# A change to a kernel

A Trainium2 kernel in raw Bass. Each change is traced through the code before it is run; then its result is given, and at the end why.

## The inputs

From the reference program:

~~~python
D_MODEL = 1024
BATCH = 1
SEQ = 256
DEPTH = 2
HEAD_DIM = D_MODEL // 8
DILATED_CONFIGS = ((128, 1), (512, 4), (2048, 16))
N_GROUPS = len(DILATED_CONFIGS)
N_SLOT_HEADS = 4
N_ATTN_HEADS = N_GROUPS * N_SLOT_HEADS
QKV_WIDTH = 3 * N_ATTN_HEADS * HEAD_DIM
ATTN_WIDTH = N_SLOT_HEADS * HEAD_DIM
N_MEM = 256
N_MEM_HEADS = 4
MEM_WIDTH = N_MEM_HEADS * HEAD_DIM
N_FOURIER_GROUPS = 4
FOURIER_GROUP_DIM = HEAD_DIM
FOURIER_WIDTH = N_FOURIER_GROUPS * FOURIER_GROUP_DIM
MIX_WIDTH = ATTN_WIDTH + MEM_WIDTH
D_FF = ((8 * D_MODEL // 3 + 255) // 256) * 256
N_EXPERTS = 8
TOP_K = 2
D_FF_EXPERT = 7 * D_MODEL // 2
ALPHA = (2.0 * DEPTH) ** 0.25
BETA = (8.0 * DEPTH) ** -0.25
LN_EPS = 1e-5
NEG_INF = -1e30
N_EVEN = (DEPTH + 1) // 2
N_ODD = DEPTH // 2
kernel_name = "hybrid_dilated_fourier_memory_moe_encoder"
~~~

The reference program's inputs, by name, type and shape:

~~~text
x: float32 [1, 256, 1024]
mem: float32 [1, 256, 1024]
a_w_in: float32 [1, 1024, 5120]
a_w_mem_kv: float32 [1, 1024, 1024]
a_w_out: float32 [1, 1024, 1024]
a_ln1_g: float32 [1, 1024]
a_ln1_b: float32 [1, 1024]
a_ffn_gate: float32 [1, 1024, 2816]
a_ffn_up: float32 [1, 1024, 2816]
a_ffn_down: float32 [1, 2816, 1024]
a_ln2_g: float32 [1, 1024]
a_ln2_b: float32 [1, 1024]
b_w_in: float32 [1, 1024, 1024]
b_fourier_g: float32 [1, 4, 128]
b_w_mem_kv: float32 [1, 1024, 1024]
b_w_out: float32 [1, 1024, 1024]
b_ln1_g: float32 [1, 1024]
b_ln1_b: float32 [1, 1024]
b_router_w: float32 [1, 1024, 8]
b_router_b: float32 [1, 8]
b_moe_gate: float32 [1, 8, 1024, 3584]
b_moe_up: float32 [1, 8, 1024, 3584]
b_moe_down: float32 [1, 8, 3584, 1024]
b_ln2_g: float32 [1, 1024]
b_ln2_b: float32 [1, 1024]
~~~

## The kernel

This version passes the check below. Parts that the changes do not touch are left out, as marked.

~~~python
import concourse.bass as bass
from concourse import mybir
from contextlib import ExitStack
def hybrid_encoder(nc, t):
    f32, f32r, i32 = mybir.dt.float32, mybir.dt.float32r, mybir.dt.int32
    ALU, ACT, AX = mybir.AluOpType, mybir.ActivationFunctionType, mybir.AxisListType
    P = 128
    _, S, D = t["x"].shape
    TT = S // P
    KC = D // P
    NM = t["mem"].shape[1]
    HD = D // 8
    NS = 4
    NG = 3
    AW = NS * HD
    FF = t["a_ffn_gate"].shape[2]
    NE, FE = t["b_moe_gate"].shape[1], t["b_moe_gate"].shape[3]
    PW = 512
    UNIT = 2048
    SCALE = float(HD) ** -0.5
    DEPTH = 2
    ALPHA = (2.0 * DEPTH) ** 0.25
    EPS = 1e-5
    NH = NG * NS
    assert (P, TT, KC, NM, AW) == (128, 2, 8, S, PW)
    PANEL = KC * PW // UNIT
    PROJ = t["a_w_in"].shape[2] // PW
    U_MEM_A = 0
    U_MEM_B = U_MEM_A + 2 * PANEL
    U_IN_A = U_MEM_B + 2 * PANEL
    U_OUT_A = U_IN_A + PROJ * PANEL
    U_FFN = U_OUT_A + 2 * PANEL
    FULL = FF // PW
    REST = FF - FULL * PW
    assert KC * REST == UNIT
    U_FFN_DOWN = U_FFN + FULL * 2 * PANEL + 2
    FCH = FF // P
    U_IN_B = U_FFN_DOWN + FCH // 2
    U_OUT_B = U_IN_B + 2 * PANEL
    U_MOE = U_OUT_B + 2 * PANEL
    STEPS = FE // PW
    STEP_U = 6
    EXP_U = STEPS * STEP_U
    PASS_U = NE * EXP_U
    R = 6
    RD = 3
    CAP = P
    ctx = ExitStack()
    with ctx:
        base = (nc.sbuf_base + 31) // 32 * 32
        SLOT = UNIT * 4
        def at(name, shape, dt, off):
            return nc.alloc_sbuf_tensor_at(name, shape, dt, offset=base + off)
        RAW = at("RAW", [P, R, UNIT], f32, 0)
        HI = at("HI", [P, R, UNIT], f32r, R * SLOT)
        EXT = (R + RD) * SLOT
        EXT2 = EXT + RD * SLOT
        LOD = at("LOD", [P, RD, UNIT], f32r, EXT2)
        LOE = at("LOE", [P, RD, UNIT], f32r, EXT2 + RD * SLOT)
        REST0 = EXT2 + 2 * RD * SLOT
        EXTB = EXT2 + RD * SLOT
        QKT = at("QKT", [P, 2 * NH, S], f32, EXT)
        V = at("V", [P, TT, NG * AW], f32, EXTB)
        TAIL = EXTB + TT * NG * AW * 4
        STG = at("STG", [P, 2, TT, PW], f32, TAIL)
        PT = at("PT", [P, 8, P], f32, TAIL)
        MASK = at("MASK", [P, TT, PW], f32, TAIL + 8192)
        HTH = at("HTH", [P, FCH, S], f32r, EXT)
        HTL = at("HTL", [P, FCH, S], f32r, EXTB)
        UF = at("UF", [P, TT, PW], f32, EXT)
        DFTP = at("DFTP", [P, TT, 2 * S], f32, EXT + 4096)
        DFTC = at("DFTC", [P, 2, P], f32, EXT + 8192)
        FA = at("FA", [P, NS, 2 * S], f32, EXT + 9216)
        FG = at("FG", [P, AW], f32, EXT + 17408)
        STGB = at("STGB", [P, TT, PW], f32, EXTB + 2 * SLOT)
        PTB = at("PTB", [P, 4, P], f32, EXTB + 2 * SLOT + 4096)
        X = at("X", [P, TT, D], f32, REST0)
        XTH = at("XTH", [P, KC, S], f32r, REST0 + 8192)
        XTL = at("XTL", [P, KC, S], f32r, REST0 + 16384)
        MIXH = at("MIXH", [P, KC, S], f32r, REST0 + 8192)
        MIXL = at("MIXL", [P, KC, S], f32r, REST0 + 16384)
        M0 = REST0 + 24576
        MEMX = at("MEMX", [P, TT, D], f32, RD * 0 + EXT)
        MTH = at("MTH", [P, KC, S], f32r, M0)
        MTL = at("MTL", [P, KC, S], f32r, M0 + 8192)
        PR = at("PR", [P, 2, TT, PW], f32, M0)
        LNG = at("LNG", [P, D], f32, M0)
        LNB = at("LNB", [P, D], f32, M0 + 4096)
        SIG = at("SIG", [P, TT, PW], f32, M0 + 8192)
        HB = at("HB", [P, TT, PW], f32, M0 + 12288)
        M1 = M0 + 16384
        QMT = at("QMT", [P, NS, S], f32, M1)
        KMT = [at("KMT0", [P, NS, S], f32, M1 + 4096), at("KMT1", [P, NS, S], f32, M1 + 8192)]
        VM = [at("VM0", [P, TT, PW], f32, M1 + 12288), at("VM1", [P, TT, PW], f32, M1 + 16384)]
        C0 = M1 + 20480
        IDN = at("IDN", [P, P], f32, C0)
        SM = at("SM", [P, 152], f32, C0 + 512)
        C1 = C0 + 512 + 608
        XG = at("XG", [P, TT, D], f32, REST0 + 8192)
        XEH = at("XEH", [P, KC, CAP], f32r, M0)
        XEL = at("XEL", [P, KC, CAP], f32r, M0 + 4096)
        ESIG = at("ESIG", [P, PW], f32, M0 + 8192)
        EH = at("EH", [P, PW], f32, M0 + 10240)
        EHTH = at("EHTH", [P, PW // P, CAP], f32r, M0 + 12288)
        EHTL = at("EHTL", [P, PW // P, CAP], f32r, M0 + 14336)
        YH = at("YH", [P, D], f32r, M1)
        YL = at("YL", [P, D], f32r, M1 + 4096)
        Y = at("Y", [P, D], f32, M1)
        CURS = at("CURS", [P, TT, CAP], f32r, M1 + 8192)
        CURT = at("CURT", [P, TT, P], f32r, M1 + 9216)
        IOT = at("IOT", [P, P], f32, C1)
        TRI = at("TRI", [P, 2 * P], f32, C1 + 512)
        RTH = at("RTH", [P, KC, S], f32r, REST0 + 16384)
        RTL = at("RTL", [P, KC, S], f32r, M0 + 8192)
        RW = at("RW", [P, KC, NE], f32, C1 + 1536)
        RWP = at("RWP", [P, KC, P], f32r, M1 + 4096)
        LT = at("LT", [2 * NE, S], f32, M1 + 8192)
        RB = at("RB", [P, NE], f32, C1 + 1792)
        RC = at("RC", [P, TT, NE, NE], f32, M1 + 1024)
        RC2 = at("RC2", [P, TT, NE, NE], f32, M1 + 1536)
        RC3 = at("RC3", [P, TT, NE, NE], f32, M1 + 2048)
        LOWM = at("LOWM", [P, NE, NE], f32, C1 + 1824)
        RS = at("RS", [P, 8, TT, NE], f32, M1 + 2816)
        POSC = at("POSC", [P, TT, 2, NE + 1], f32, M1 + 11776)
        CURC = at("CURC", [P, TT, 2], f32, M1 + 11936)
        CNT = at("CNT", [1, 8], f32, M1 + 11968)
        NP_ = at("NP_", [1, 8], i32, M1 + 12000)
        CG = at("CG", [P, 1], f32, M1 + 12064)
        EARLY = [at("EARLY0", [P, UNIT], f32, M1 + 12288), at("EARLY1", [P, UNIT], f32, REST0 + 16384)]
        LNG4 = at("LNG4", [P, D], f32, REST0 + 16384)
        LNB4 = at("LNB4", [P, D], f32, REST0 + 20480)
        MX, NMX, SUM, RSUM = SM[:, 0:2], SM[:, 2:4], SM[:, 4:6], SM[:, 6:8]
        MXB, NMXB, SUMB, RSUMB = SM[:, 8:10], SM[:, 10:12], SM[:, 12:14], SM[:, 14:16]
        BN = SM[:, 16:64].rearrange("p (t s) -> p t s", t=2)
        MV = SM[:, 64:68].rearrange("p (t s) -> p t s", t=2)
        VE, RSTD = SM[:, 68:70], SM[:, 70:72]
        FBN = SM[:, 72:120].rearrange("p (g s) -> p g s", g=8)
        FMV = SM[:, 120:136].rearrange("p (g s) -> p g s", g=8)
        FVE, FRS = SM[:, 136:144], SM[:, 144:152]
        PS = ctx.enter_context(nc.psum_tensor("PS", [P, 8, PW], f32))
        def sem(name):
            return ctx.enter_context(nc.semaphore(name))
        raw_in = [sem(f"raw_in{i}") for i in range(R)]
        early_in = [sem("early_in0"), sem("early_in1")]
        hi_done = sem("hi_done")
        lo_done = sem("lo_done")
        used = sem("used")
# ... lines 148 to 167 left out
        gat_done, xeh_done, xel_done = sem("gat_done"), sem("xeh_done"), sem("xel_done")
# ... lines 169 to 175 left out
        def rows(w, k0, k1, c0, cn):
            return w[k0 * P:k1 * P, bass.ds(c0, cn)].rearrange("(c p) n -> p c n", p=P)
        def panel_units(w, c0):
            return [rows(w, 4 * h, 4 * h + 4, c0, PW) for h in range(PANEL)]
        def out_units(w):
            return [rows(w, 4 * h, 4 * h + 4, n * PW, PW) for h in range(2) for n in range(2)]
# ... lines 182 to 197 left out
        assert len(dense_units) == U_MOE
        def expert_unit(kind, e, p, h):
            if kind == "down":
                w = t["b_moe_down"][0, e, bass.ds(p * PW + h * 2 * P, 2 * P), :]
                return w.rearrange("(c p) n -> p c n", p=P)
            w = t["b_moe_gate" if kind == "gate" else "b_moe_up"]
            return w[0, e, 4 * h * P:(4 * h + 4) * P, bass.ds(p * PW, PW)].rearrange("(c p) n -> p c n", p=P)
        GATE_UP = [("gate", 0), ("gate", 1), ("up", 0), ("up", 1)]
        DOWN = [("down", 0), ("down", 1)]
        def slot_of(o):
            return (U_MOE + o) % R, (U_MOE + o) // R + 1
        EARLY_U = EXP_U - 2
        EARLY_E = 1
        def split_slot(o):
            return (o + RD) % R
        def lo_slot(s):
            return LOD[:, s] if s < RD else LOE[:, s - RD]
        F_MEM, F_X = 0, 4
        F_K = 8
        F_X1 = F_K + 2 * 9
        F_H = F_X1 + 4
        F_X2 = F_H + 2 * (FULL + 1)
        F_QB = F_X2 + 4
        F_X3 = F_QB + 2
        TH = {F_MEM: 0, F_X: 4, F_X1: 8, F_H: 12, F_X2: 12 + 2 * (FULL + 1), F_X3: 16 + 2 * (FULL + 1)}
        def fbank(f):
            return PS[:, 4 + f % 4]
        def fill_view(f, dst):
            c, w = dst.shape[1], dst.shape[2]
            return fbank(f)[:, 0:c * w].rearrange("p (c w) -> p c w", w=w)
        KPAN = {0: (0, KMT[0]), 2: (1, KMT[1])}
# ... lines 229 to 231 left out
        PAN_OUT_A, PAN_B, PAN_OUT_B = 14, 14, 16
        JOBS = [("slot", h, h) for h in range(NS)] + [("mem0", h, NS + h) for h in range(NS)]
        JOBS += [("mem1", h, NS + h) for h in range(NS)]
        JOBS_A, JOBS_B = range(0, 2 * NS), range(2 * NS, 3 * NS)
        def width(j):
            return PW if JOBS[j][0] == "slot" else S
        def blocks(j):
            out = [(tt, kt * P) for kt in range(TT) for tt in range(TT)]
            if JOBS[j][0] == "slot":
                out += [(tt, grp * P) for grp in (2, 3) for tt in range(TT)]
            return out
        def score_bank(j, tt):
            if j in JOBS_A:
                return PS[:, 2 * (j % 2) + tt, 0:width(j)]
            return PS[:, 4 + j % 2, tt * S:(tt + 1) * S]
        def scores_of(j):
            if j in JOBS_A:
                return PS[:, 2 * (j % 2):2 * (j % 2) + 2, 0:width(j)]
            return PS[:, 4 + j % 2].rearrange("p (t s) -> p t s", t=TT)
        def prob_blocks(j):
            if j in JOBS_A:
                return PS[:, 4:6].rearrange("p b n -> p (b n)")[:, 0:len(blocks(j)) * P]
            return PS[:, 6]
        def prob_sbuf(j):
            return (PT if j in JOBS_A else PTB)[:, 0:len(blocks(j)), :].rearrange("p b n -> p (b n)")
        O_FOURIER = 2 * NS
        def o_index(j):
            return j if j < O_FOURIER else j + NS
        def out_bank(i):
            if i < O_FOURIER:
                return PS[:, 6 + i % 2, 0:S]
            if i < O_FOURIER + NS:
                return PS[:, i - O_FOURIER, 0:S]
            return PS[:, 7, 0:S]
        def half_bank(half, tt):
            return half * 2 + tt
        @block.sync
        def _(sp):
            sp.dma_start(IDN[:, :], t["c_ident"]).then_inc(idn_in, 16)
            for u, src in enumerate(dense_units):
                if u == 1:
# ... lines 273 to 275 left out
                elif u == 2:
                    sp.dma_start(X[:, :, :], t["x"][0].rearrange("(p t) d -> p t d", t=TT)).then_inc(x_in, 16)
                if u >= R:
                    sp.wait_ge(lo_done, u - R + 1)
                c = src.shape[1]
                sp.dma_start(RAW[:, u % R].rearrange("p (c n) -> p c n", c=c), src).then_inc(raw_in[u % R], 16)
            def load(ub, kind, e, p, h, o):
                sp.wait_ge(lo_done, ub + (o - R + 1))
                s, _turn = slot_of(o)
                c = 2 if kind == "down" else 4
                sp.dma_start(RAW[:, s].rearrange("p (c n) -> p c n", c=c),
                             expert_unit(kind, e, p, h)).then_inc(raw_in[s], 16)
            def early(h):
                src = expert_unit("down", EARLY_E, STEPS - 1, h)
                sp.dma_start(EARLY[h][:, :].rearrange("p (c n) -> p c n", c=2), src).then_inc(early_in[h], 16)
            def expert(q, e):
                ub = q * PASS_U + e * EXP_U + U_MOE
                for i, (kind, h) in enumerate(GATE_UP):
                    load(ub, kind, e, 0, h, i)
                def panel(p, prev, up, early_buffers=False):
                    for i, (kind, h) in enumerate(GATE_UP):
                        load(up, kind, e, p, h, 4 + i)
                    load(up, "down", e, prev, 0, 8)
                    if early_buffers:
                        sp.wait_ge(o_done, 4 * NS)
                        early(0)
                    load(up, "down", e, prev, 1, 9)
                    if early_buffers:
                        sp.wait_ge(lg_done, 1)
                        early(1)
                first = 1
                if q == 0 and isinstance(e, int) and e == 0:
                    panel(1, 0, ub, True)
                    first = 2
                with sp.Fori(first, STEPS) as p:
                    panel(p, p - 1, ub + (p - 1) * STEP_U)
                if not (q == 0 and isinstance(e, int) and e == EARLY_E):
                    for i, (kind, h) in enumerate(DOWN):
                        load(ub, kind, e, STEPS - 1, h, EARLY_U + i)
            expert(0, 0)
            expert(0, EARLY_E)
            with sp.Fori(EARLY_E + 1, NE) as e:
                expert(0, e)
            sp.wait_ge(route_done, 1)
            n_pass = sp.value_load(NP_[0:1, 0:1], min_val=1, max_val=2)
            with sp.If(n_pass > 1):
                with sp.Fori(0, NE) as e:
                    expert(1, e)
            sp.wait_ge(lo_done, U_MOE + (EARLY_E + 1) * EXP_U)
            sp.dma_start(LNG4[:, :], t["b_ln2_g"][0].partition_broadcast(P)).then_inc(ln4_in, 16)
            sp.dma_start(LNB4[:, :], t["b_ln2_b"][0].partition_broadcast(P)).then_inc(ln4_in, 16)
            for tt in range(TT):
                sp.wait_ge(x_done, 6 + tt + 1)
                sp.dma_start(t["out"][0].rearrange("(p t) d -> p t d", t=TT)[:, tt, :], X[:, tt, :]).then_inc(out_done, 16)
            sp.wait_ge(out_done, 16 * TT)
        @block.gpsimd
        def _(gp):
            gp.wait_ge(used, 4)
            gp.dma_start(MASK[:, :, :], t["c_mask"]).then_inc(mask_in, 16)
            norms = [("a_ln1_g", "a_ln1_b", ol_done, 2 * NS),
# ... lines 336 to 354 left out
        def _(act):
            def hi(u):
                act.wait_ge(raw_in[u % R], 16 * (u // R + 1))
                if u >= RD:
                    act.wait_ge(used, u - RD + 1)
                nc.scalar.activation(HI[:, u % RD], RAW[:, u % R], ACT.Copy).then_inc(hi_done, 1)
            def hi_fill(f, dst):
                act.wait_ge(tp_done, f + 1)
                nc.scalar.activation(dst, fill_view(f, dst), ACT.Copy).then_inc(th_done, 1)
            def hi_fills(f0, dst, js=range(2 * TT)):
                for j in js:
                    tt, k = divmod(j, 2)
                    hi_fill(f0 + j, dst[:, 4 * k:4 * k + 4, tt * P:(tt + 1) * P])
            def panel_out(n, dst, lo_bank):
                u = 2 * n if n < PAN_B else U_IN_B + 2 * (n - PAN_B)
                act.wait_ge(used, u + PANEL)
                if n in KPAN and KPAN[n][0] >= 2:
                    act.wait_ge(tp_done, F_K + 2 * (KPAN[n][0] - 1))
                nc.scalar.activation(dst, PS[:, lo_bank:lo_bank + 2], ACT.Copy).then_inc(pan_free, 1)
            def exps(j):
                act.wait_ge(mx_done, j + 1)
                b, w = j % 2, width(j)
                nmx, total = (NMX, SUM) if b == 0 else (NMXB, SUMB)
                for tt in range(TT):
                    nc.scalar.activation(PR[:, b, tt, 0:w], PR[:, b, tt, 0:w], ACT.Exp, bias=nmx[:, tt:tt + 1],
                                         scale=SCALE, accum_out=total[:, tt:tt + 1]).then_inc(ex_done, 1)
            def probs_t(j):
                act.wait_ge(ptp_done, j + 1)
                if j > 0:
                    act.wait_ge(o_done, o_index(j - 1) + 1)
                nc.scalar.activation(prob_sbuf(j), prob_blocks(j), ACT.Copy).then_inc(pt_done, 1)
            def job_hi(j):
                mix_hi(o_index(j), JOBS[j][2])
            def mix_hi(i, chunk):
                act.wait_ge(o_done, i + 1)
                nc.scalar.activation(MIXH[:, chunk, :], out_bank(i), ACT.Copy).then_inc(oh_done, 1)
            def deviation(k, tt):
                act.wait_ge(var_done, TT * k + tt + 1)
                nc.scalar.activation(RSTD[:, tt:tt + 1], VE[:, tt:tt + 1], ACT.Sqrt).then_inc(sd_done, 1)
            def hi_first(o):
                s, turn = slot_of(o)
                act.wait_ge(raw_in[s], turn * 16)
                nc.scalar.activation(HI[:, split_slot(o)], RAW[:, s], ACT.Copy).then_inc(hi_done, 1)
# ... lines 398 to 430 left out
            def sigmoids(p, w):
                act.wait_ge(used, U_FFN + 4 * p + (2 if p < FULL else 1))
                if p > 0:
                    act.wait_ge(h_done, p)
                for tt in range(TT):
                    nc.scalar.activation(SIG[:, tt, 0:w], PS[:, tt, 0:w], ACT.Sigmoid).then_inc(sig_done, 1)
            def hidden_hi(p, c):
                for tt in range(TT):
                    hi_fill(F_H + 2 * p + tt, HTH[:, 4 * p:4 * p + c, tt * P:(tt + 1) * P])
# ... lines 440 to 490 left out
            deviation(2, 0)
            act.wait_ge(used, U_MOE)
            hi_fills(F_X3, RTH, range(0, 2))
            deviation(2, 1)
# ... lines 495 to 500 left out
            nc.scalar.activation(X[:, :, :], XG[:, :, :], ACT.Copy, scale=ALPHA).then_inc(xs_done, 1)
            def hi_expert(ub, turns, o, all_turns=False):
                s, turn = slot_of(o)
                if not all_turns and o % R >= EARLY_U % R:
                    turn -= 1
                act.wait_ge(raw_in[s], (turns + turn) * 16)
                act.wait_ge(used, ub + (o - R + 1))
                nc.scalar.activation(HI[:, split_slot(o)], RAW[:, s], ACT.Copy).then_inc(hi_done, 1)
            def hi_early(h):
                act.wait_ge(early_in[h], 16)
                act.wait_ge(used, U_MOE + EARLY_E * EXP_U + EARLY_U + (h - R + 1))
                nc.scalar.activation(HI[:, split_slot(EARLY_U + h)], EARLY[h][:, :], ACT.Copy).then_inc(hi_done, 1)
            def gathered_hi(gb):
                for k in range(2):
                    act.wait_ge(gat_done, gb + k + 1)
                    nc.scalar.activation(XEH[:, 4 * k:4 * k + 4, :].rearrange("p c s -> p (c s)"), PS[:, 5 + k],
                                         ACT.Copy).then_inc(xeh_done, 1)
            def y_hi():
                for half in range(2):
                    nc.scalar.activation(YH[:, half * PW:(half + 1) * PW], PS[:, 2 + half], ACT.Copy,
                                         scale=CG[:, 0:1]).then_inc(yh_done, 1)
            def expert(q, e, back=None, all_turns=False, early=False):
                ub = q * PASS_U + e * EXP_U + U_MOE
                te = q * (PASS_U // R) + e * (EXP_U // R)
                st = q * NE * STEPS + e * STEPS
                def sigmoid(u, step, o):
                    act.wait_ge(used, u + (o + 1))
                    nc.scalar.activation(ESIG[:, :], PS[:, 0], ACT.Sigmoid).then_inc(esig_done, 1)
                def hidden_hi_e(step):
                    act.wait_ge(et_done, step + 1)
                    nc.scalar.activation(EHTH[:, :, :].rearrange("p c s -> p (c s)"), PS[:, 4],
                                         ACT.Copy).then_inc(eth_done, 1)
                if back is not None:
                    hi_expert(ub, te, 0, all_turns)
                    hi_expert(ub, te, 1, all_turns)
                    act.wait_ge(used, ub)
                    y_hi()
                    hi_expert(ub, te, 2, all_turns)
                    hi_expert(ub, te, 3, all_turns)
                    hi_expert(ub, te, 4, all_turns)
                if back is None:
                    hi_expert(ub, te, 6, all_turns)
                sigmoid(ub, st, 1)
                for o in ((7, 8) if back is None else (5, 6, 7, 8)):
                    hi_expert(ub, te, o, all_turns)
                hidden_hi_e(st)
                sigmoid(ub, st + 1, 5)
                act.wait_ge(ct_done, q * NE + e + 1)
                nc.scalar.activation(CURT[:, :, :].rearrange("p t s -> p (t s)"), PS[:, 5, 0:2 * P],
                                     ACT.Copy).then_inc(ctt_done, 1)
                nc.scalar.activation(CG[:, :], PS[:, 5, 2 * P:2 * P + 1], ACT.Copy).then_inc(ctt_done, 1)
                hi_expert(ub, te, 9, all_turns)
                with act.Fori(2, STEPS) as p:
                    up, tp = ub + (p - 1) * STEP_U, te + (p - 1)
                    for o in (4, 5, 6, 7, 8):
                        hi_expert(up, tp, o, all_turns)
                    hidden_hi_e(st + p - 1)
                    sigmoid(up, st + p, 5)
                    hi_expert(up, tp, 9, all_turns)
                for h in range(2):
                    if early:
                        hi_early(h)
                    else:
                        hi_expert(ub, te, EARLY_U + h, all_turns)
                hidden_hi_e(st + STEPS - 1)
                gathered_hi(e * 2 + (q * 18 + 2))
            gathered_hi(0)
            expert(0, 0, all_turns=True)
            expert(0, EARLY_E, 0, all_turns=True, early=True)
            with act.Fori(EARLY_E, NE - 1) as b:
                expert(0, b + 1, b)
            act.wait_ge(route_done, 1)
            n_pass = act.value_load(NP_[0:1, 0:1], min_val=1, max_val=2)
            with act.If(n_pass > 1):
                gathered_hi(18)
                with act.Fori(0, NE) as e:
                    expert(1, e, e + (NE - 1))
            act.wait_ge(used, n_pass * PASS_U + U_MOE)
            act.wait_ge(ctt_done, n_pass * (2 * NE))
            for half in range(2):
                nc.scalar.activation(Y[:, half * PW:(half + 1) * PW], PS[:, 2 + half], ACT.Copy,
# ... lines 582 to 585 left out
        def _(dve):
            chain = [0]
            def link(ins):
                mark(ins)
                settle()
            def mark(ins):
                chain[0] += 1
                ins.then_inc(v_chain, 1)
            def settle(n=None):
                dve.wait_ge(v_chain, chain[0] if n is None else n)
            def lo(u):
                dve.wait_ge(hi_done, u + 1)
                nc.vector.tensor_tensor(LOD[:, u % RD], RAW[:, u % R], HI[:, u % RD].bitcast(f32),
                                        ALU.subtract).then_inc(lo_done, 1)
            def lo_fills(f0, hi_t, lo_t, k0=0, c=4, n=2 * TT, js=None):
                for j in (range(n) if js is None else js):
                    tt, k = divmod(j, 2) if n == 2 * TT else (j, k0)
                    f = f0 + j
                    s0 = next(b for b in sorted(TH, reverse=True) if b <= f)
                    sl = (slice(None), slice(4 * k, 4 * k + c), slice(tt * P, (tt + 1) * P))
                    dve.wait_ge(th_done, TH[s0] + f - s0 + 1)
                    nc.vector.tensor_tensor(lo_t[sl], fill_view(f, lo_t[sl]), hi_t[sl].bitcast(f32),
                                            ALU.subtract).then_inc(tp_free, 1)
            def transposed_panel(f0, dst):
                for b in range(2):
                    dve.wait_ge(tp_done, f0 + b + 1)
                    d = dst[:, 2 * b:2 * b + 2, :]
                    nc.vector.tensor_copy(d, fill_view(f0 + b, d)).then_inc(tp_free, 1)
# ... lines 614 to 627 left out
            def maxima(j):
                mx, nmx = (MX, NMX) if j % 2 == 0 else (MXB, NMXB)
                dve.wait_ge(sc_free, j + 1)
                link(nc.vector.tensor_reduce(mx, PR[:, j % 2, :, 0:width(j)], AX.X, ALU.max))
                nc.vector.tensor_scalar(nmx, mx, -SCALE, None, ALU.mult).then_inc(mx_done, 1)
            def normalise(j):
                b, w = j % 2, width(j)
                total, r = (SUM, RSUM) if b == 0 else (SUMB, RSUMB)
                dve.wait_ge(ex_done, TT * (j + 1))
                link(nc.vector.reciprocal(r, total))
                for tt in range(TT):
                    nc.vector.tensor_scalar(PR[:, b, tt, 0:w], PR[:, b, tt, 0:w], r[:, tt:tt + 1], None,
                                            ALU.mult).then_inc(pn_done, 1)
            def job_lo(j):
                mix_lo(o_index(j), JOBS[j][2])
            def mix_lo(i, chunk):
                dve.wait_ge(oh_done, i + 1)
                nc.vector.tensor_tensor(MIXL[:, chunk, :], out_bank(i), MIXH[:, chunk, :].bitcast(f32),
                                        ALU.subtract).then_inc(ol_done, 1)
            def lo_first(o):
                dve.wait_ge(hi_done, U_MOE + o + 1)
                nc.vector.tensor_tensor(lo_slot(split_slot(o)), RAW[:, slot_of(o)[0]], HI[:, split_slot(o)].bitcast(f32),
                                        ALU.subtract).then_inc(lo_done, 1)
            def residual(k, tt, units):
                dve.wait_ge(*((sum_done, k + 1) if tt == 0 else (used, units)))
                for half in range(2):
                    x = X[:, tt, half * PW:(half + 1) * PW]
                    mark(nc.vector.scalar_tensor_tensor(out=x, in0=x, scalar=ALPHA, in1=PS[:, half_bank(half, tt)],
                                                        op0=ALU.mult, op1=ALU.add))
# ... lines 657 to 681 left out
            def x_halves(tt):
                return [X[:, tt, half * PW:(half + 1) * PW] for half in range(2)]
# ... lines 684 to 722 left out
            def gated(p, w):
                dve.wait_ge(sig_done, TT * (p + 1))
                nc.vector.tensor_tensor(SIG[:, :, 0:w], PS[:, 0:2, 0:w], SIG[:, :, 0:w], ALU.mult).then_inc(gs_done, 1)
            def hidden(p, w):
                dve.wait_ge(used, U_FFN + 4 * p + (4 if p < FULL else 2))
                dve.wait_ge(gs_done, p + 1)
                if p > 0:
                    dve.wait_ge(tp_done, F_H + 2 * p)
                nc.vector.tensor_tensor(HB[:, :, 0:w], PS[:, 2:4, 0:w], SIG[:, :, 0:w], ALU.mult).then_inc(h_done, 1)
            def hidden_lo(p, c):
                lo_fills(F_H + 2 * p, HTH, HTL, k0=p, c=c, n=TT)
# ... lines 734 to 835 left out
            link(nc.vector.tensor_reduce(rank, RC[:, :, :, :], AX.X, ALU.add))
            nc.vector.tensor_scalar(sel, rank, 1.5, None, ALU.is_lt).then_inc(le_done, 1)
            dve.wait_ge(ex8_done, 1)
            dve.wait_ge(le_done, 1)
# ... lines 840 to 850 left out
            def slot_map(e, n):
                nc.vector.tensor_copy(CURC[:, :, :], POSC[:, :, :, bass.ds(e, 1)].rearrange("p t k o -> p t (k o)")
                                      ).then_inc(cur_col, 1)
                dve.wait_ge(cur_col, n + 1)
                for tt in range(TT):
                    nc.vector.tensor_scalar(CURS[:, tt, :], IOT[:, :], CURC[:, tt, 0:1], None,
                                            ALU.is_equal).then_inc(cur_done, 1)
            def lo_expert(ub, o):
                s, _turn = slot_of(o)
                dve.wait_ge(hi_done, ub + (o + 1))
                nc.vector.tensor_tensor(lo_slot(split_slot(o)), RAW[:, s], HI[:, split_slot(o)].bitcast(f32),
                                        ALU.subtract).then_inc(lo_done, 1)
            def lo_early(h):
                dve.wait_ge(hi_done, U_MOE + EARLY_E * EXP_U + EARLY_U + h + 1)
                s = split_slot(EARLY_U + h)
                nc.vector.tensor_tensor(lo_slot(s), EARLY[h][:, :], HI[:, s].bitcast(f32),
                                        ALU.subtract).then_inc(lo_done, 1)
            def gathered_lo(gb):
                for k in range(2):
                    chunks = slice(4 * k, 4 * k + 4)
                    dve.wait_ge(xeh_done, gb + (k + 1))
                    nc.vector.tensor_tensor(XEL[:, chunks, :].rearrange("p c s -> p (c s)"), PS[:, 5 + k],
                                            XEH[:, chunks, :].rearrange("p c s -> p (c s)").bitcast(f32),
                                            ALU.subtract).then_inc(xel_done, 1)
            def y_lo(n):
                for half in range(2):
                    cols = slice(half * PW, (half + 1) * PW)
                    dve.wait_ge(yh_done, n + (half + 1))
                    nc.vector.scalar_tensor_tensor(out=YL[:, cols], in0=PS[:, 2 + half], scalar=CG[:, 0:1],
                                                   in1=YH[:, cols].bitcast(f32), op0=ALU.mult,
                                                   op1=ALU.subtract).then_inc(yl_done, 1)
            def send_back(n):
                for i in range(4):
                    tt, half = divmod(i, 2)
                    x = X[:, tt, half * PW:(half + 1) * PW]
                    dve.wait_ge(scat_done, n + (i + 1))
                    nc.vector.tensor_tensor(x, x, PS[:, 4 + i], ALU.add).then_inc(acc_done, 1)
            def expert(q, e, back=None, early=False):
                ub = q * PASS_U + e * EXP_U + U_MOE
                st = q * NE * STEPS + e * STEPS
                tn = q * NE + e
                def gated_e(step):
                    dve.wait_ge(esig_done, step + 1)
                    nc.vector.tensor_tensor(ESIG[:, :], PS[:, 0], ESIG[:, :], ALU.mult).then_inc(egs_done, 1)
                def hidden_e(u, step, o):
                    dve.wait_ge(used, u + (o + 1))
                    dve.wait_ge(egs_done, step + 1)
                    nc.vector.tensor_tensor(EH[:, :], PS[:, 1], ESIG[:, :], ALU.mult).then_inc(eh_done, 1)
                def hidden_lo_e(step):
                    dve.wait_ge(eth_done, step + 1)
                    nc.vector.tensor_tensor(EHTL[:, :, :].rearrange("p c s -> p (c s)"), PS[:, 4],
                                            EHTH[:, :, :].rearrange("p c s -> p (c s)").bitcast(f32),
                                            ALU.subtract).then_inc(etl_done, 1)
                if back is not None:
                    lo_expert(ub, 0)
                    lo_expert(ub, 1)
                    y_lo(back * 2)
                    lo_expert(ub, 2)
                    lo_expert(ub, 3)
                    lo_expert(ub, 4)
                if back is None:
                    lo_expert(ub, 6)
                    gated_e(st)
                else:
                    gated_e(st)
                    lo_expert(ub, 5)
                    send_back(back * 4)
                    lo_expert(ub, 6)
                hidden_e(ub, st, 3)
                lo_expert(ub, 7)
                lo_expert(ub, 8)
                hidden_lo_e(st)
                gated_e(st + 1)
                dve.wait_ge(ct_done, tn + 1)
                slot_map(e + 1, tn + (q + 1))
                lo_expert(ub, 9)
                with dve.Fori(2, STEPS) as p:
                    up = ub + (p - 1) * STEP_U
                    lo_expert(up, 4)
                    hidden_e(up, st + p - 1, 4 - STEP_U + 3)
                    for o in (5, 6, 7, 8):
                        lo_expert(up, o)
                    hidden_lo_e(st + p - 1)
                    gated_e(st + p)
                    lo_expert(up, 9)
                last = (lambda h: lo_early(h)) if early else (lambda h: lo_expert(ub, EARLY_U + h))
                last(0)
                hidden_e(ub, st + STEPS - 1, EXP_U - 5)
                last(1)
                hidden_lo_e(st + STEPS - 1)
                gathered_lo(e * 2 + (q * 18 + 2))
            slot_map(0, 0)
            lo_first(4)
            gathered_lo(0)
            lo_first(5)
            dve.wait_ge(xs_done, 1)
            expert(0, 0)
            expert(0, EARLY_E, 0, early=True)
            with dve.Fori(EARLY_E, NE - 1) as b:
                expert(0, b + 1, b)
            dve.wait_ge(route_done, 1)
            n_pass = dve.value_load(NP_[0:1, 0:1], min_val=1, max_val=2)
            with dve.If(n_pass > 1):
                dve.wait_ge(gat_done, 18)
                nc.vector.tensor_scalar(POSC[:, :, 0, :], POSC[:, :, 0, :], -float(CAP), None,
                                        ALU.add).then_inc(shift_done, 1)
                dve.wait_ge(shift_done, 1)
                slot_map(0, NE + 1)
                gathered_lo(18)
                with dve.Fori(0, NE) as e:
                    expert(1, e, e + (NE - 1))
            for tt in range(TT):
                norm(3, tt, LNG4, LNB4, [PS[:, 4 + 2 * tt + half] for half in range(2)], X)
        @block.tensor
        def _(pe):
            def three(out, xh, xl, wh, wl, first, last):
                nc.tensor.matmul(out, xh, wh, start=first, stop=False)
                nc.tensor.matmul(out, xh, wl, start=False, stop=False)
                return nc.tensor.matmul(out, xl, wh, start=False, stop=last)
            def fills(f0, src, n=2 * TT):
                for j in range(n):
                    tt, k = divmod(j, 2)
                    fill(f0 + j, [src[:, tt, (4 * k + i) * P:(4 * k + i + 1) * P] for i in range(4)])
            def fill(f, blocks):
                if f >= 4:
                    pe.wait_ge(tp_free, f - 3)
                for i, blk in enumerate(blocks):
                    last = nc.tensor.transpose(fbank(f)[:, i * P:(i + 1) * P], blk, IDN[:, :])
                last.then_inc(tp_done, 1)
            def panel_fills(f0, stg):
                for b in range(2):
                    fill(f0 + b, [stg[:, tt, h * HD:(h + 1) * HD] for h in (2 * b, 2 * b + 1) for tt in range(TT)])
            def unit(u, xh, xl, k0, c, banks, first, last):
# ... lines 984 to 986 left out
                wl = LOD[:, u % RD].rearrange("p (c n) -> p c n", c=c)
                pe.wait_ge(lo_done, u + 1)
                for i in range(c):
                    for half in range(len(banks)):
                        for tt in range(TT):
                            tok, col = slice(tt * P, (tt + 1) * P), slice(half * n, (half + 1) * n)
                            ins = three(PS[:, banks[half] + tt, 0:n], xh[:, k0 + i, tok], xl[:, k0 + i, tok],
                                        wh[:, i, col], wl[:, i, col], first and i == 0, last and i == c - 1)
                ins.then_inc(used, 1)
            def tile_fills(f0, src, n_norm, tt):
                pe.wait_ge(x_done, TT * n_norm + tt + 1)
                for k in range(2):
                    fill(f0 + 2 * tt + k, [src[:, tt, (4 * k + i) * P:(4 * k + i + 1) * P] for i in range(4)])
# ... lines 1000 to 1033 left out
            def panel(u, xh, xl, bank):
                unit(u, xh, xl, 0, 4, (bank,), True, False)
                unit(u + 1, xh, xl, 4, 4, (bank,), False, True)
# ... lines 1037 to 1051 left out
            def probs_t(j):
                pe.wait_ge(pn_done, TT * (j + 1))
                if j > 0:
                    pe.wait_ge(pt_done, j)
                for b, (tt, col) in enumerate(blocks(j)):
                    last = nc.tensor.transpose(prob_blocks(j)[:, b * P:(b + 1) * P], PR[:, j % 2, tt, col:col + P],
                                               IDN[:, :])
                last.then_inc(ptp_done, 1)
# ... lines 1060 to 1080 left out
            def out_unit(u0, k):
                unit(u0 + k, MIXH, MIXL, 4 * (k // 2), 4, (2 * (k % 2),), k < 2, k >= 2)
# ... lines 1083 to 1135 left out
            def hidden_fills(p, c):
                pe.wait_ge(h_done, p + 1)
                for tt in range(TT):
                    fill(F_H + 2 * p + tt, [HB[:, tt, i * P:(i + 1) * P] for i in range(c)])
# ... lines 1140 to 1215 left out
            nc.tensor.matmul(PS[0:1, 2, 2 * NE:3 * NE], ones[:, 0:1], sel[:, 1, :], start=False,
                             stop=True).then_inc(pos_done, 1)
            pe.wait_ge(route_done, 1)
            def gather(cur):
                pe.wait_ge(cur_done, cur)
                for c in range(KC):
                    for tt in range(TT):
                        last = nc.tensor.matmul(PS[:, 5 + c // 4, (c % 4) * P:(c % 4 + 1) * P],
                                                XG[:, tt, c * P:(c + 1) * P], CURS[:, tt, :].bitcast(f32),
                                                start=(tt == 0), stop=(tt == TT - 1))
                    if c % 4 == 3:
                        last.then_inc(gat_done, 1)
            def scatter():
                for i in range(4):
                    tt, half = divmod(i, 2)
                    cols = slice(half * PW, (half + 1) * PW)
                    nc.tensor.matmul(PS[:, 4 + i], CURT[:, tt, :], YH[:, cols], start=True, stop=False)
                    nc.tensor.matmul(PS[:, 4 + i], CURT[:, tt, :], YL[:, cols], start=False, stop=True
                                     ).then_inc(scat_done, 1)
            def expert_in(ub, o, k0, bank):
                s = split_slot(o)
                wh = HI[:, s].rearrange("p (c n) -> p c n", c=4)
                wl = lo_slot(s).rearrange("p (c n) -> p c n", c=4)
                pe.wait_ge(lo_done, ub + (o + 1))
                for i in range(4):
                    last = three(PS[:, bank], XEH[:, k0 + i, :], XEL[:, k0 + i, :], wh[:, i, :], wl[:, i, :],
                                 k0 + i == 0, k0 + i == KC - 1)
                last.then_inc(used, 1)
            def expert_down(ub, o, first, last_panel):
                for h in range(2):
                    s = split_slot(o + h)
                    wh = HI[:, s].rearrange("p (c n) -> p c n", c=2)
                    wl = lo_slot(s).rearrange("p (c n) -> p c n", c=2)
                    pe.wait_ge(lo_done, ub + (o + h + 1))
                    for i in range(2):
                        for half in range(2):
                            cols = slice(half * PW, (half + 1) * PW)
                            last = three(PS[:, 2 + half], EHTH[:, 2 * h + i, :], EHTL[:, 2 * h + i, :],
                                         wh[:, i, cols], wl[:, i, cols], first and h == 0 and i == 0,
                                         last_panel and h == 1 and i == 1)
                    last.then_inc(used, 1)
            def hidden_t(step):
                pe.wait_ge(eh_done, step + 1)
                for i in range(PW // P):
                    last = nc.tensor.transpose(PS[:, 4, i * P:(i + 1) * P], EH[:, i * P:(i + 1) * P], IDN[:, :])
                last.then_inc(et_done, 1)
            def expert(q, e, back=None):
                ub = q * PASS_U + e * EXP_U + U_MOE
                st = q * NE * STEPS + e * STEPS
                tn = q * NE + e
                gn = e * 2 + (q * 18 + 1)
                pe.wait_ge(xel_done, gn)
                expert_in(ub, 0, 0, 0)
                pe.wait_ge(xel_done, gn + 1)
                expert_in(ub, 1, 4, 0)
                expert_in(ub, 2, 0, 1)
                expert_in(ub, 3, 4, 1)
                if back is not None:
                    pe.wait_ge(yl_done, back * 2 + 2)
                    scatter()
                pe.wait_ge(egs_done, st + 1)
                expert_in(ub, 4, 0, 0)
                expert_in(ub, 5, 4, 0)
                if back is not None:
                    pe.wait_ge(acc_done, back * 4 + 8)
                hidden_t(st)
                pe.wait_ge(cur_done, (tn + (q + 1)) * TT)
                for tt in range(TT):
                    nc.tensor.transpose(PS[:, 5, tt * P:(tt + 1) * P], CURS[:, tt, :].bitcast(f32), IDN[:, :])
                for tt in range(TT):
                    last = nc.tensor.matmul(PS[:, 5, TT * P:TT * P + 1], CURS[:, tt, :].bitcast(f32),
                                            CURC[:, tt, 1:2], start=(tt == 0), stop=(tt == TT - 1))
                last.then_inc(ct_done, 1)
                expert_in(ub, 6, 0, 1)
                expert_in(ub, 7, 4, 1)
                pe.wait_ge(etl_done, st + 1)
                expert_down(ub, 8, True, False)
                with pe.Fori(2, STEPS) as p:
                    up = ub + (p - 1) * STEP_U
                    pe.wait_ge(egs_done, st + p)
                    expert_in(up, 4, 0, 0)
                    expert_in(up, 5, 4, 0)
                    hidden_t(st + p - 1)
                    expert_in(up, 6, 0, 1)
                    expert_in(up, 7, 4, 1)
                    pe.wait_ge(etl_done, st + p)
                    expert_down(up, 8, False, False)
                hidden_t(st + STEPS - 1)
                gather((tn + (q + 2)) * TT)
                pe.wait_ge(etl_done, st + STEPS)
                expert_down(ub, EXP_U - 2, False, True)
            gather(TT)
            expert(0, 0)
            with pe.Fori(0, NE - 1) as b:
                expert(0, b + 1, b)
            n_pass = pe.value_load(NP_[0:1, 0:1], min_val=1, max_val=2)
            with pe.If(n_pass > 1):
                pe.wait_ge(xeh_done, 18)
                pe.wait_ge(xel_done, 18)
                gather((NE + 2) * TT)
                with pe.Fori(0, NE) as e:
                    expert(1, e, e + (NE - 1))
            pe.wait_ge(acc_done, n_pass * (4 * NE))
            pe.wait_ge(xel_done, n_pass * 18)
            for i in range(4):
                tt, half = divmod(i, 2)
                cols = slice(half * PW, (half + 1) * PW)
# ... lines 1323 to 1325 left out
                nc.tensor.matmul(PS[:, 4 + i], CURT[:, tt, :].bitcast(f32), Y[:, cols], start=False,
                                 stop=True).then_inc(fscat_done, 1)
def _constants(shapes):
    import numpy as np
# ... lines 1330 to 1362 left out
def kernel(**inputs):
# ... lines 1364 to 1370 left out
    for name, a in given.items():
        arrays[f"in_{name}"] = a
        tensors[name] = nc.dram_tensor(f"in_{name}", a.shape, mybir.dt.from_np(a.dtype), kind="ExternalInput").ap()
    tensors["out"] = nc.dram_tensor("out_0", given["x"].shape, mybir.dt.float32, kind="ExternalOutput").ap()
# ... lines 1375 to 1378 left out
~~~

## The check

Each version is built for the chip and then run in the instruction-level simulator with its race detector on. The run must end, and the outputs must be finite and agree with the reference within bounds. A version can fail by a data race, a semaphore race, a deadlock, NaN or inf, wrong values, a read of memory that it has not written, or a refusal by the build. The simulator fills memory that was never written with NaN and refuses most reads of bytes that still belong to an earlier tile.

## Change 1, to the kernel above

~~~diff
--- before.py
+++ after.py
@@ -207,7 +207,7 @@
         def slot_of(o):
             return (U_MOE + o) % R, (U_MOE + o) // R + 1
         EARLY_U = EXP_U - 2
-        EARLY_E = 1
+        GATHERS = 2 * NE
         def split_slot(o):
             return (o + RD) % R
         def lo_slot(s):
@@ -286,7 +286,7 @@
                 sp.dma_start(RAW[:, s].rearrange("p (c n) -> p c n", c=c),
                              expert_unit(kind, e, p, h)).then_inc(raw_in[s], 16)
             def early(h):
-                src = expert_unit("down", EARLY_E, STEPS - 1, h)
+                src = expert_unit("down", NE - 1, STEPS - 1, h)
                 sp.dma_start(EARLY[h][:, :].rearrange("p (c n) -> p c n", c=2), src).then_inc(early_in[h], 16)
             def expert(q, e):
                 ub = q * PASS_U + e * EXP_U + U_MOE
@@ -309,19 +309,19 @@
                     first = 2
                 with sp.Fori(first, STEPS) as p:
                     panel(p, p - 1, ub + (p - 1) * STEP_U)
-                if not (q == 0 and isinstance(e, int) and e == EARLY_E):
+                if not (q == 0 and isinstance(e, int) and e == NE - 1):
                     for i, (kind, h) in enumerate(DOWN):
                         load(ub, kind, e, STEPS - 1, h, EARLY_U + i)
             expert(0, 0)
-            expert(0, EARLY_E)
-            with sp.Fori(EARLY_E + 1, NE) as e:
+            with sp.Fori(1, NE - 1) as e:
                 expert(0, e)
+            expert(0, NE - 1)
             sp.wait_ge(route_done, 1)
             n_pass = sp.value_load(NP_[0:1, 0:1], min_val=1, max_val=2)
             with sp.If(n_pass > 1):
                 with sp.Fori(0, NE) as e:
                     expert(1, e)
-            sp.wait_ge(lo_done, U_MOE + (EARLY_E + 1) * EXP_U)
+            sp.wait_ge(lo_done, U_MOE + PASS_U)
             sp.dma_start(LNG4[:, :], t["b_ln2_g"][0].partition_broadcast(P)).then_inc(ln4_in, 16)
             sp.dma_start(LNB4[:, :], t["b_ln2_b"][0].partition_broadcast(P)).then_inc(ln4_in, 16)
             for tt in range(TT):
@@ -508,7 +508,7 @@
                 nc.scalar.activation(HI[:, split_slot(o)], RAW[:, s], ACT.Copy).then_inc(hi_done, 1)
             def hi_early(h):
                 act.wait_ge(early_in[h], 16)
-                act.wait_ge(used, U_MOE + EARLY_E * EXP_U + EARLY_U + (h - R + 1))
+                act.wait_ge(used, U_MOE + (NE - 1) * EXP_U + EARLY_U + (h - R + 1))
                 nc.scalar.activation(HI[:, split_slot(EARLY_U + h)], EARLY[h][:, :], ACT.Copy).then_inc(hi_done, 1)
             def gathered_hi(gb):
                 for k in range(2):
@@ -519,7 +519,7 @@
                 for half in range(2):
                     nc.scalar.activation(YH[:, half * PW:(half + 1) * PW], PS[:, 2 + half], ACT.Copy,
                                          scale=CG[:, 0:1]).then_inc(yh_done, 1)
-            def expert(q, e, back=None, all_turns=False, early=False):
+            def expert(q, e, back=None, all_turns=False, last=False):
                 ub = q * PASS_U + e * EXP_U + U_MOE
                 te = q * (PASS_U // R) + e * (EXP_U // R)
                 st = q * NE * STEPS + e * STEPS
@@ -558,21 +558,22 @@
                     sigmoid(up, st + p, 5)
                     hi_expert(up, tp, 9, all_turns)
                 for h in range(2):
-                    if early:
+                    if last:
                         hi_early(h)
                     else:
                         hi_expert(ub, te, EARLY_U + h, all_turns)
                 hidden_hi_e(st + STEPS - 1)
-                gathered_hi(e * 2 + (q * 18 + 2))
+                if not last:
+                    gathered_hi(e * 2 + (q * GATHERS + 2))
             gathered_hi(0)
             expert(0, 0, all_turns=True)
-            expert(0, EARLY_E, 0, all_turns=True, early=True)
-            with act.Fori(EARLY_E, NE - 1) as b:
-                expert(0, b + 1, b)
+            with act.Fori(0, NE - 2) as b:
+                expert(0, b + 1, b, all_turns=True)
+            expert(0, NE - 1, NE - 2, all_turns=True, last=True)
             act.wait_ge(route_done, 1)
             n_pass = act.value_load(NP_[0:1, 0:1], min_val=1, max_val=2)
             with act.If(n_pass > 1):
-                gathered_hi(18)
+                gathered_hi(GATHERS)
                 with act.Fori(0, NE) as e:
                     expert(1, e, e + (NE - 1))
             act.wait_ge(used, n_pass * PASS_U + U_MOE)
@@ -861,7 +862,7 @@
                 nc.vector.tensor_tensor(lo_slot(split_slot(o)), RAW[:, s], HI[:, split_slot(o)].bitcast(f32),
                                         ALU.subtract).then_inc(lo_done, 1)
             def lo_early(h):
-                dve.wait_ge(hi_done, U_MOE + EARLY_E * EXP_U + EARLY_U + h + 1)
+                dve.wait_ge(hi_done, U_MOE + (NE - 1) * EXP_U + EARLY_U + h + 1)
                 s = split_slot(EARLY_U + h)
                 nc.vector.tensor_tensor(lo_slot(s), EARLY[h][:, :], HI[:, s].bitcast(f32),
                                         ALU.subtract).then_inc(lo_done, 1)
@@ -885,7 +886,7 @@
                     x = X[:, tt, half * PW:(half + 1) * PW]
                     dve.wait_ge(scat_done, n + (i + 1))
                     nc.vector.tensor_tensor(x, x, PS[:, 4 + i], ALU.add).then_inc(acc_done, 1)
-            def expert(q, e, back=None, early=False):
+            def expert(q, e, back=None, last=False):
                 ub = q * PASS_U + e * EXP_U + U_MOE
                 st = q * NE * STEPS + e * STEPS
                 tn = q * NE + e
@@ -933,30 +934,31 @@
                     hidden_lo_e(st + p - 1)
                     gated_e(st + p)
                     lo_expert(up, 9)
-                last = (lambda h: lo_early(h)) if early else (lambda h: lo_expert(ub, EARLY_U + h))
-                last(0)
+                final = (lambda h: lo_early(h)) if last else (lambda h: lo_expert(ub, EARLY_U + h))
+                final(0)
                 hidden_e(ub, st + STEPS - 1, EXP_U - 5)
-                last(1)
+                final(1)
                 hidden_lo_e(st + STEPS - 1)
-                gathered_lo(e * 2 + (q * 18 + 2))
+                if not last:
+                    gathered_lo(e * 2 + (q * GATHERS + 2))
             slot_map(0, 0)
             lo_first(4)
             gathered_lo(0)
             lo_first(5)
             dve.wait_ge(xs_done, 1)
             expert(0, 0)
-            expert(0, EARLY_E, 0, early=True)
-            with dve.Fori(EARLY_E, NE - 1) as b:
+            with dve.Fori(0, NE - 2) as b:
                 expert(0, b + 1, b)
+            expert(0, NE - 1, NE - 2, last=True)
             dve.wait_ge(route_done, 1)
             n_pass = dve.value_load(NP_[0:1, 0:1], min_val=1, max_val=2)
             with dve.If(n_pass > 1):
-                dve.wait_ge(gat_done, 18)
+                dve.wait_ge(gat_done, GATHERS)
                 nc.vector.tensor_scalar(POSC[:, :, 0, :], POSC[:, :, 0, :], -float(CAP), None,
                                         ALU.add).then_inc(shift_done, 1)
                 dve.wait_ge(shift_done, 1)
                 slot_map(0, NE + 1)
-                gathered_lo(18)
+                gathered_lo(GATHERS)
                 with dve.Fori(0, NE) as e:
                     expert(1, e, e + (NE - 1))
             for tt in range(TT):
@@ -1259,11 +1261,11 @@
                 for i in range(PW // P):
                     last = nc.tensor.transpose(PS[:, 4, i * P:(i + 1) * P], EH[:, i * P:(i + 1) * P], IDN[:, :])
                 last.then_inc(et_done, 1)
-            def expert(q, e, back=None):
+            def expert(q, e, back=None, last=False):
                 ub = q * PASS_U + e * EXP_U + U_MOE
                 st = q * NE * STEPS + e * STEPS
                 tn = q * NE + e
-                gn = e * 2 + (q * 18 + 1)
+                gn = e * 2 + (q * GATHERS + 1)
                 pe.wait_ge(xel_done, gn)
                 expert_in(ub, 0, 0, 0)
                 pe.wait_ge(xel_done, gn + 1)
@@ -1301,22 +1303,24 @@
                     pe.wait_ge(etl_done, st + p)
                     expert_down(up, 8, False, False)
                 hidden_t(st + STEPS - 1)
-                gather((tn + (q + 2)) * TT)
+                if not last:
+                    gather((tn + (q + 2)) * TT)
                 pe.wait_ge(etl_done, st + STEPS)
                 expert_down(ub, EXP_U - 2, False, True)
             gather(TT)
             expert(0, 0)
-            with pe.Fori(0, NE - 1) as b:
+            with pe.Fori(0, NE - 2) as b:
                 expert(0, b + 1, b)
+            expert(0, NE - 1, NE - 2, last=True)
             n_pass = pe.value_load(NP_[0:1, 0:1], min_val=1, max_val=2)
             with pe.If(n_pass > 1):
-                pe.wait_ge(xeh_done, 18)
-                pe.wait_ge(xel_done, 18)
+                pe.wait_ge(xeh_done, GATHERS)
+                pe.wait_ge(xel_done, GATHERS)
                 gather((NE + 2) * TT)
                 with pe.Fori(0, NE) as e:
                     expert(1, e, e + (NE - 1))
+                pe.wait_ge(xel_done, 2 * GATHERS + 2)
             pe.wait_ge(acc_done, n_pass * (4 * NE))
-            pe.wait_ge(xel_done, n_pass * 18)
             for i in range(4):
                 tt, half = divmod(i, 2)
                 cols = slice(half * PW, (half + 1) * PW)
~~~

### Trace

1. The diff, hunk by hunk.
   - `EARLY_E` is dropped and `GATHERS = 2 * NE` (16) added.
   - SP `early(h)` fetches the down weights of expert 7. The skipped `DOWN` loads move to expert 7, its loop becomes 1..6 plus a static expert 7, and the `LNG4` wait becomes `lo_done >= U_MOE + PASS_U`.
   - ACT: the `hi_early` wait moves to expert 7. `expert` gets `last`, `gathered_hi` is skipped when `last`, pass 0 uses `all_turns=True` everywhere, and 18 becomes `GATHERS`.
   - DVE: `lo_early` moves, `last` becomes a parameter, the lambda becomes `final`, and `gathered_lo` is skipped when `last`. The wait on `gat_done` changes to 16.
   - PE: `expert` gets `last=False`, `gn` uses `GATHERS`, and `gather` goes under `if not last:`. A static expert 7 is added, and the final `xel_done` wait moves inside the `If`.

2. Constants. D is 1024, so FE is 3584, STEPS = 7, EXP_U = 42, EARLY_U = 40, PASS_U = 336, CAP = 128. `slot_of(40)` and `slot_of(41)` share their slots with every o where o % 6 is 4 or 5.

3. Do the raw slot counts still match? In pass 0 every unit before o = 40 of expert 7 is loaded through RAW, so slot turns run with no gap, and `all_turns=True` (no `turn -= 1`) is right for experts 0 to 7. Expert 7 skips 40 and 41, so pass 1 sees one increment fewer on exactly the slots with o % 6 >= 4. The default `all_turns=False` subtracts one there. For example expert(1,0), o = 4 needs turns + turn - 1, and that is what arrives. The counts agree.

4. Do the EARLY bytes survive until expert 7? `EARLY0` spans M1+12288 to M1+20480. `POSC` ends at M1+11920, and `CURC`, `CNT`, `NP_`, `CG` end by M1+12068. `Y`, `YH`, `YL` end by M1+8192, and `CURS`, `CURT` end by M1+10240. `EARLY1` spans REST0+16384 to REST0+24576. `XG` ends at REST0+16384 and `XEH` starts at M0 = REST0+24576. The only later writers are `LNG4` and `LNB4`, behind `lo_done >= U_MOE + 336`. That value needs `lo_early(1)` of expert 7, the last reader. No overlap in time.

5. Does SP stall on the skipped loads? In pass 1, `load` for o = 4 waits `lo_done >= ub - 1`, which counts `lo_early(0)`. `hi_early` and `lo_early` still increment `hi_done` and `lo_done`, so the unit numbering has no hole.

6. `hi_early(h)` waits `used >= U_MOE + 294 + 40 + h - 5`, the same distance as in `hi_expert`, and `early_in[h] >= 16` has one DMA behind it. This is satisfiable.

7. Gather counts as intended. `gather(TT)` gives `gat_done` 2, and experts 0 to 6 should add 14, making 16 = `GATHERS`. In pass 1, `gather((NE + 2) * TT)` waits `cur_done` 20, which matches slot maps 1 + 8 + 1 at two each. The last `xel_done` of pass 1 is 18 + 16 = 34 = `2 * GATHERS + 2`. On paper these agree.

8. The new name `last` on each engine. Is it rebound between the signature and the test?
   - ACT `expert`: the nested `sigmoid` and `hidden_hi_e` assign nothing called `last`, and the printed body does not either. The test sees the parameter.
   - DVE `expert`: the old `last = (lambda ...)` became `final`, so `if not last:` also sees the parameter.
   - PE `expert`: the body contains, at its own level and not in a helper, `last = nc.tensor.matmul(PS[:, 5, TT * P:TT * P + 1], ...)` followed by `last.then_inc(ct_done, 1)`. The rebound local is the parameter itself. The later line `if not last:` tests the matmul's instruction object, on which a method has just been called. Nothing printed gives that object a false truth value, so `not last` is False in every call.

9. Trip by trip on PE. `gather(TT)` before the experts is unconditional: `gat_done` = 2. `expert(0, 0)` enters with `last=False` and rebinds it at the `ct_done` matmul. It then runs `hidden_t(st + 6)`, skips `gather((0 + 2) * TT)`, waits `etl_done >= 7` and runs `expert_down(ub, 40, False, True)`. The traced body of `Fori(0, NE - 2)` skips the gather as well, and so does the static expert 7. No pass-0 instruction raises `gat_done` beyond 2.

10. The consumers do not skip. In ACT `expert(0, 0, all_turns=True)`, `last` is False, so `gathered_hi(0 * 2 + 2)` is emitted and waits `gat_done >= 3`. It stops there with `xeh_done` = 2. DVE `gathered_lo(2)` waits `xeh_done >= 3`, so `xel_done` stays at 2. PE finishes expert 0's down units, because ACT and DVE emit `hi_expert` 40/41 and `hidden_hi_e`, `hidden_lo_e` before the gathered part. It then enters the loop with b = 0, e = 1, where `gn` = 2 + 0 + 1 = 3 and `pe.wait_ge(xel_done, 3)` never passes.

11. Could another increment of `gat_done` rescue it? The printed code increments it only in `gather`. The remaining call is in the `n_pass > 1` branch, after the loop PE cannot enter. SP may fetch some units of expert 1 ahead and then stalls on `lo_done`, since DVE is stopped. PE waits on DVE, DVE on ACT, and ACT on a PE instruction that was never emitted.

12. Does anything fail before that point? Up to the end of expert 0 the streams differ only in the missing gather into PS banks 5 and 6, and removing it adds no access. `slot_map(1, 1)` still writes `CURS` after `ct_done`. The SP early DMAs in expert 0 keep their waits `o_done` and `lg_done`, and only their DRAM source changed, to expert 7's rows, which exist. The matmul object under `not` is ordinary Python, so the build has no operand to refuse.

13. The omitted lines (`unit`, `norm`, `values` and others) do not bear on the rebinding, which is wholly printed.

14. Weighing. The slot, turn, EARLY lifetime and count checks close. The rebound `last` in PE's `expert` removes every gather inside the experts, on every schedule and for any routing. The forecast is a hang at the start of expert 1, with ACT at `gat_done >= 3`, DVE at `xeh_done >= 3` and PE at `xel_done >= 3`.

Verdict before the run: it deadlocks (chance of passing: 2 in 100).

### Result

The version deadlocked.

~~~text
DeadlockException: Deadlock detected!
simulate(): machine quiescent with 9 timeline(s) still parked — deadlock:
  Core 0: DVE waits for ACT, ACT waits for PE, PE waits for DVE.
  The program has branches, so an instruction said to be still to come may never run.
  Core 0: DVE is stuck at I-2520 (TensorTensor, kernel.py:873): xeh_done (Sem162) is 2 and must be >= 3. ACT I-1266 (Activation, kernel.py:516) would add 1, but ACT is stuck at it; 7 more instructions would add to it.
  Core 0: ACT is stuck at I-1266 (Activation, kernel.py:516): gat_done (Sem161) is 2 and must be >= 3. PE I-6472 (Matmult, kernel.py:1225) would add 1, but comes 541 instructions after I-6953, where PE is stuck; 1 more instruction would add to it.
  Core 0: PE is stuck at I-6953 (FusedRegOps, just before kernel.py:969): xel_done (Sem163) is 2 and must be >= 3. DVE I-2520 (TensorTensor, kernel.py:873) would add 1, but DVE is stuck at it; 7 more instructions would add to it.
  Core 0: SP is stuck at I-414 (DMACopy, kernel.py:286): lo_done (Sem109) is 115 and must be >= 116. DVE I-2535 (TensorTensor, kernel.py:862) would add 1, but comes 5 instructions after I-2520, where DVE is stuck; 53 more instructions would add to it.
  Core 0: PL is stuck at I-6872 (EventSemaphore, just after kernel.py:341): barrier_Pool_Activ
~~~

## Trying a fix

Steps 8 to 10 found this fault: the ct_done matmul in PE `expert` rebinds `last`. The message matches: `gat_done` 2 with ACT needing 3, `xeh_done` 2 with DVE needing 3, `xel_done` 2 with PE needing 3. A repair must leave the parameter intact; no other printed `expert` rebinds it.

~~~diff
--- before.py
+++ after.py
@@ -1286,7 +1286,7 @@
                     nc.tensor.transpose(PS[:, 5, tt * P:(tt + 1) * P], CURS[:, tt, :].bitcast(f32), IDN[:, :])
                 for tt in range(TT):
-                    last = nc.tensor.matmul(PS[:, 5, TT * P:TT * P + 1], CURS[:, tt, :].bitcast(f32),
+                    gate = nc.tensor.matmul(PS[:, 5, TT * P:TT * P + 1], CURS[:, tt, :].bitcast(f32),
                                             CURC[:, tt, 1:2], start=(tt == 0), stop=(tt == TT - 1))
-                last.then_inc(ct_done, 1)
+                gate.then_inc(ct_done, 1)
                 expert_in(ub, 6, 0, 1)
                 expert_in(ub, 7, 4, 1)
~~~

With `gate` holding the matmul, experts 0 to 6 gather and `gat_done` reaches 16; expert 7 skips on PE, ACT and DVE alike. Without the final `xel_done` wait, bank 5 is still covered, because `etl_done` follows the reads behind `ctt_done`. The remaining risk is a second pass: `slot_map(0, NE + 1)` rewrites `CURS` after the unused map built in expert 7, and DVE's wait on `shift_done` separates the two writes. That weighs little. Chance of passing: 88 in 100.

The patched version passed the check.

The pass, not run on a chip, confirms that the gathers of experts 0 to 6 are emitted again and the streams run to the end. The rename cures the fault, adds no wait and gives up nothing of the change. Whether a second pass ran is not shown, so the forecast's remark on `CURS` stays untested. DVE still builds an unused map in expert 7.

## Why change 1 failed

The deciding rule is Python's and shows in the code: a parameter is an ordinary local name, and an assignment in the function's own body replaces its value for every later test. Before the change PE's `expert` had no such parameter and gathered unconditionally, so its local `last` did no harm.

A chip would hang too (not run): every increment still emitted that could satisfy these waits comes at or behind one of them, and the Trainium skill's hang guide lists unsatisfiable semaphore waits as a cause of hangs.

The trace in hindsight. The forecast was right, and by the real cause. Step 8 decided it by asking on each engine whether `last` is rebound before the test; steps 9 and 10 gave the exact stuck values. A phrase of step 11 is false: it speaks of "the loop PE cannot enter", but PE does enter it, as step 10 says, and parks in its first trip, so it cannot leave the loop; the conclusion stands. Step 8 assumed that the instruction object counts as true, and the result bears this out. Step 11's claim that SP stalls on `lo_done` is confirmed at 115 against 116. The checks in steps 3 to 7 on turns, the `EARLY` lifetime and the gather counts mostly concern code beyond the hang. They fit the pass of the patched version, as far as its run went.

To carry over. When a change adds a flag parameter to a builder function, search that function's own body for an assignment to the same name before the flag is tested, separately for each engine. Then count the increments actually emitted against the waits on the other engines.
